# A change to a kernel

A Trainium2 kernel in raw Bass. Each change is traced through the code before it is run; then its result is given, and at the end why.

## The inputs

From the reference program:

~~~python
D_MODEL = 1024
BATCH = 1
SEQ = 512
DEPTH = 1
CHUNK = 64
BAND_CHUNKS = 9
ATTN_HEADS = 8
HEAD_DIM = 64
ATTN_WIDTH = ATTN_HEADS * HEAD_DIM
POOL_WINDOWS = (2, 4, 8, 16)
POOL_GROUPS = len(POOL_WINDOWS)
POOL_WIDTH = D_MODEL // 2
POOL_GROUP_DIM = POOL_WIDTH // POOL_GROUPS
MAX_REL_DIST = 256
N_REL = 2 * MAX_REL_DIST + 1
D_FF = 2816
CONV_WIDTH = 3
N_BRANCH = 2
IN_WIDTH = 3 * ATTN_WIDTH + POOL_WIDTH + N_BRANCH * D_MODEL
EPS = 1e-6
D_MIX = D_MODEL
D_PLE = 256
DA = D_MIX // 2
HA = 4
DA_V = DA // HA
DA_QK = DA_V // 2
DB = D_MIX - DA
HB = 16
DB_H = DB // HB
D_IN = 3 * DA + 3 * DB
GRID_W = 64
WIN_R = 8
WIN_C = 16
Q_COLS = 16
K_COLS = 32
ROPE_THETA = 10000.0
Q_BLOCK = 128
NEG = -1e30
N_GROUPS = 4
EXPERTS_PER_GROUP = 8
N_EXPERTS = N_GROUPS * EXPERTS_PER_GROUP
TOP_K = 2
D_EXPERT = 512
MOE_BLOCK = 128
_drawn_inputs = setup_inputs
def setup_inputs(seed=0):
    out = dict(first_inputs(seed))
    for name, value in second_inputs(seed + 1).items():
        if name != "x":
            out[name + "_2"] = value
    return out
def setup_inputs(seed=0):
    import zlib
    import numpy as np
    out = dict(_drawn_inputs(seed))
    spreads = {}
    factors = {'b_gate': 7.363,
     'rel_bias': 3.162,
     'conv_b': 3.314,
     'g_mix_2': 3.873,
     'g_qa_2': 4.955,
     'g_ka_2': 4.646,
     'lam_q1_2': 3.019,
     'g_sub_2': 5.012,
     'g_qb_2': 8.0,
     'g_kb_2': 8.0,
     'rpb_2': 5.716,
     'g_ffn_2': 3.219,
     'g_plg_2': 32.985,
     'g_ple_2': 35.725}
    for name, (base, spread) in spreads.items():
        noise = np.random.default_rng([zlib.crc32(name.encode()), seed]).standard_normal(out[name].shape)
        drawn = base * np.exp(spread * noise) if base else spread * noise
        out[name] = __import__('jax').numpy.asarray(drawn.astype(out[name].dtype))
    for name, factor in factors.items():
        out[name] = (out[name] * factor).astype(out[name].dtype)
    return out
~~~

## The kernel

This version passes the check below. Parts that the changes do not touch are left out, as marked.

~~~python
from collections import deque
from contextlib import ExitStack
import numpy as np
import concourse.bass as bass
from concourse import mybir
F32 = mybir.dt.float32
F32R = mybir.dt.float32r
I32 = mybir.dt.int32
ACT = mybir.ActivationFunctionType
ALU = mybir.AluOpType
AX = mybir.AxisListType.X
NTOK, D = 512, 1024
TT, KD = 4, 8
UNIT = 2048
NS = 4
NSPLIT = 3
# ... lines 17 to 19 left out
R0 = HT0 + 8192
# ... lines 21 to 29 left out
LAM0 = 0.8 - 0.6 * float(np.exp(0.0))
KB = [0, 8, 24, 32]
# ... lines 32 to 54 left out
def ffn_order():
    steps = [([0, 1, 2], [0, 1])]
    for n in range(1, 5):
# ... lines 58 to 64 stand in the diff
        keys += [("ap", i), ("ga", i), ("gb", i)]
# ... lines 66 to 82 left out
def stagger(count, steps, gap=3):
    for n in range(gap * (count - 1) + steps):
        for t in range(count):
            if 0 <= n - gap * t < steps:
                yield t, n - gap * t
class Psum:
    def __init__(self):
        self.filled, self.emptied, self.at, self.turn = [0] * 8, [0] * 8, {}, 0
    def put(self, key, banks=range(8), counted=True):
        b = banks[self.turn % len(banks)]
        self.turn += 1
        self.at[key] = (b, self.filled[b], self.emptied[b])
        self.filled[b] += counted
        self.emptied[b] += 1
class Steps:
    def __init__(self, sem):
        self.sem, self.n = sem, 0
    def mark(self, ins):
        ins.then_inc(self.sem, 1)
        self.n += 1
def build(nc, x_d, wd, w1_d, w3_d, w2_d, cols_d, rows_d, cst_d, wr_d, wpg_d, pT_d, tb_d, nb_d, out_d):
    with ExitStack() as ctx:
        def sb(name, shape, dt=F32):
            return ctx.enter_context(nc.sbuf_tensor(name, shape, dt))
        def sem(name):
            return ctx.enter_context(nc.semaphore(name))
        X = sb("X", [128, TT, D])
        cols = sb("cols", [128, NCOLS])
        rows = sb("rows", [128, NROWS])
        rowb = sb("rowb", [128, D])
# ... lines 113 to 120 left out
        def overlay(name, o, *shape, dt=F32R):
            with ExitStack() as s:
                if o:
                    s.enter_context(nc.sbuf_tensor(name + "_before", [128, o], F32))
                return s.enter_context(nc.sbuf_tensor(name, [128, *shape], dt))
# ... lines 126 to 131 stand in the diff
        ST = [overlay(f"ST{i}", A0 + 10240 + 512 * i, NTOK) for i in range(6)]
        YH, YL = ([overlay(f"{n}{i}", A0 + 13312 + o + 2048 * i, D) for i in range(3)] for n, o in (("YH", 0), ("YL", 1024)))
# ... lines 134 to 140 left out
        def col(name, i=0, n=1):
            o = COLS[name][0]
            return cols[:, o + i:o + i + n]
# ... lines 144 to 149 left out
        ident = con("ident")
        iota = con("iota")
        def mem(o, *shape):
            n = int(np.prod(shape))
            assert o + n <= M_SZ, (o, shape)
            v = M[:, o:o + n]
            if len(shape) == 2:
                v = v.rearrange("p (a b) -> p a b", a=shape[0])
            if len(shape) == 3:
                v = v.rearrange("p (a b c) -> p a b c", a=shape[0], b=shape[1])
            return v
        def region(o, *shape):
            return mem(R0 + o, *shape)
# ... lines 163 to 165 left out
        def stat(n=1):
            a = st[:, o_st[0]:o_st[0] + n]
            o_st[0] += n
            assert o_st[0] <= 1760
            return a
# ... lines 171 to 179 left out
        act_own, dve_own, pool_own = (Steps(sem(n)) for n in ("act_own", "dve_own", "pool_own"))
        n_sqrt, n_scaled, n_hi, n_keep_hi, n_keep_lo = (
            sem(n) for n in ("n_sqrt", "n_scaled", "n_hi", "n_keep_hi", "n_keep_lo"))
# ... lines 183 to 185 left out
        a_neg, a_exp, a_norm, a_pv, ya_hi = (sem(n) for n in ("a_neg", "a_exp", "a_norm", "a_pv", "ya_hi"))
# ... lines 187 to 193 stand in the diff
        o_sq, o_ms, o_sqrt, o_norm, o_hi = (sem(n) for n in ("o_sq", "o_ms", "o_sqrt", "o_norm", "o_hi"))
# ... lines 195 to 199 left out
        ps = Psum()
        six = range(6)
# ... lines 202 to 257 left out
        WOVEN = [(("h", 2 + n // 4, n % 4), j) for n in range(8) for j in range(2)] + [(("vb", f), j) for f in range(4) for j in range(2)]
        woven_by = [min(len(WOVEN), (3 * i + 4) // 2) for i in range(len(DIF) + 3)]
# ... lines 260 to 267 stand in the diff
                ps.put(("ds", i, 1), range(4))
# ... lines 269 to 273 left out
            if i in TURN_AT:
                for t in range(TT):
# ... lines 276 to 292 stand in the diff
                ps.put(("no", (i - 3) // 4), [6 + (i - 3) // 4 % 2], counted=False)
            if 2 <= i <= len(NBR) + 1:
# ... lines 295 to 304 left out
        for key in ("rlt", "rk"):
# ... lines 306 to 360 left out
        def claim(e, key):
            b, _, emptied = ps.at[key]
            if emptied:
                e.wait_ge(out_of[b], emptied)
            return bank[b], full[b]
        def filled(e, key):
            b, n, _ = ps.at[key]
            e.wait_ge(full[b], n + 1)
            return bank[b], out_of[b]
        def held(key):
            b = ps.at[key][0]
            return bank[b], out_of[b]
        def fills_of(key):
            return full[ps.at[key][0]]
        def taken(e, key):
            b, _, n = ps.at[key]
            e.wait_ge(out_of[b], n + 1)
        keys, NDENSE = unit_order()
        unit = {key: n for n, key in enumerate(keys)}
# ... lines 380 to 389 left out
        slot_of, slot_round, slot_after, last_in = {}, {}, {}, {}
        for n in range(NDENSE):
            b = n % NS if n < TWO else (n - TWO) % 2
# ... lines 393 to 400 stand in the diff
                n = to_place.popleft()
                slot_of[n], slot_after[n] = open_slots.popleft()
# ... lines 403 to 435 left out
        for g, (_, u) in enumerate(QK):
# ... lines 437 to 441 left out
        for key in [("in", 4), ("wo", 0), ("in2", 0), ("in2", 2), ("in2", 4)]:
# ... lines 443 to 459 left out
        def unit_read(e, key):
            by = read_by[key]
            if isinstance(by, int):
                e.wait_ge(w_used, by)
            else:
                b, n, _ = ps.at[by]
# ... lines 466 to 472 stand in the diff
        def split_bufs(n):
            if n < NDENSE:
                return w_hi[SPLIT_BUF[n]], w_lo[SPLIT_BUF[n]]
            return PH[plg_split[n] % 2], PL[plg_split[n] % 2]
        def split_act(e, n):
            hi, _ = split_bufs(n)
            unit_ready(e, n)
            e.activation(hi[:, :], slots[slot_of[n]], ACT.Copy).then_inc(split_hi_done, 1)
        def split_dve(e, n):
            hi, lo = split_bufs(n)
            e.wait_ge(split_hi_done, split_index(n) + 1)
            e.tensor_tensor(lo[:, :], slots[slot_of[n]], hi[:, :], ALU.subtract).then_inc(split_lo_done, 1)
        def next_split_act(e, key):
            unit_read(e, key)
            split_act(e, unit[key] + NSPLIT)
        def next_split_dve(e, key):
            split_dve(e, unit[key] + NSPLIT)
        def split_ready(e, key):
            e.wait_ge(split_lo_done, split_index(unit[key]) + 1)
        def parts(key, k):
            hi, lo = split_bufs(unit[key])
            return (v[:, :].rearrange("p (k n) -> p k n", k=k) for v in (hi, lo))
        FACC = region(6144, 4, 1024)
        XNT = area(8192, 8, 512)
        NORM_XS = ([region(8256 + 1024 * i, 1024) for i in range(4)], [region(1024 * i, 1024) for i in range(4)],
                   [FACC[:, t, :] for t in range(TT)], [region(o, 1024) for o in (5120, 8192, 9216)],
                   [area(1024 * i, 1024) for i in range(3)])
        GAIN = (region(4096, 1024), region(4096, 1024), region(12288, 1024), region(12288, 1024), rowb)
        GAIN_OF = ("mix_pre", "ffn_pre", "mix2", "ffn2", "plg")
        NORM_N = (0, 4, 8, None, 12)
        NORM_ST = [[[stat(), stat(), stat()] for _ in range(TT)] for _ in range(5)]
        eps = con("eps")
        def norm_xs(R, t):
            return NORM_XS[R][t % len(NORM_XS[R])]
# ... lines 507 to 511 left out
        def norm_act(e, R, t, s):
            ss, sq, r = NORM_ST[R][t]
            if s == 0:
# ... lines 515 to 524 left out
                e.activation(sq, ss, ACT.Sqrt, scale=1.0 / D, bias=eps).then_inc(n_sqrt, 1)
            if s == 3 and R != 3:
                for h in range(2):
                    b, _ = filled(e, ("n", R, t, h))
                    e.activation(HTH[ht_place(t, h)], b[:, :].rearrange("p (k n) -> p k n", k=4), ACT.Copy).then_inc(n_hi, 1)
            if s == 3 and R == 3:
                b, empties = filled(e, ("n", 3, t, 0))
                e.activation(XNT[ht_place(t, 0)], b[:, :].rearrange("p (k n) -> p k n", k=4), ACT.Copy).then_inc(empties, 1)
                filled(e, ("o2", 3, 1))
                e.activation(XSH[:, t, :], norm_xs(R, t), ACT.Copy).then_inc(n_keep_hi, 1)
        def norm_dve(e, R, t, s):
            ss, sq, r = NORM_ST[R][t]
            if s == 1:
                e.wait_ge(n_sqrt, 4 * R + t + 1)
                dve_own.mark(e.reciprocal(r, sq))
                e.wait_ge(d_gain, 16 * (R + 1))
                if t == 3 and R == 3:
                    e.wait_ge(n_keep_lo, 1)
                if t == 3 and R in (3, 4):
                    filled(e, ("n", R, 0, 1))
                e.wait_ge(dve_own.sem, dve_own.n)
                e.scalar_tensor_tensor(out=norm_xs(R, t), in0=X[:, t, :], scalar=r, in1=GAIN[R][:, :], op0=ALU.mult,
                                       op1=ALU.mult).then_inc(n_scaled, 1)
            if s == 4 and R != 3:
                for h in range(2):
                    b, empties = held(("n", R, t, h))
                    e.wait_ge(n_hi, 2 * (NORM_N[R] + t) + h + 1)
                    e.tensor_tensor(HTL[ht_place(t, h)], b[:, :].rearrange("p (k n) -> p k n", k=4), HTH[ht_place(t, h)],
                                    ALU.subtract).then_inc(empties, 1)
            if s == 3 and R == 3:
                b, empties = filled(e, ("n", 3, t, 1))
                e.tensor_copy(XNT[ht_place(t, 1)], b[:, :].rearrange("p (k n) -> p k n", k=4)).then_inc(empties, 1)
        def keep_pool(e, t, s):
            if s == 4:
                e.wait_ge(n_keep_hi, t + 1)
                e.tensor_tensor(XSL[:, t, :], norm_xs(3, t), XSH[:, t, :], ALU.subtract).then_inc(n_keep_lo, 1)
        def norm_pe(e, R, t):
            e.wait_ge(n_scaled, 4 * R + t + 1)
            for h in range(2):
                b, fills = claim(e, ("n", R, t, h))
                for k in range(4):
                    at = (4 * h + k) * 128
                    m = e.transpose(b[:, k * 128:(k + 1) * 128], norm_xs(R, t)[:, at:at + 128], ident)
                m.then_inc(fills, 1)
# ... lines 569 to 624 left out
        def gemm3_T(e, key, n0, out, fills, hi, lo, k0=0):
# ... lines 626 to 631 left out
        ht = [[v[:, k, :] for k in range(KD)] for v in (HTH, HTL)]
# ... lines 633 to 661 left out
        def evac_act(e, dst, key, scale=None):
            b, empties = filled(e, key)
            e.activation(dst, b[:, :], ACT.Copy, **({} if scale is None else {"scale": scale})).then_inc(empties, 1)
        def evac_dve(e, dst, key, scale=None):
            b, empties = filled(e, key)
            if scale is None:
                e.tensor_copy(dst, b[:, :]).then_inc(empties, 1)
            else:
                e.tensor_scalar(dst, b[:, :], scale, None, ALU.mult).then_inc(empties, 1)
        def load_dense(e, n):
            if slot_after[n] is not None:
                e.wait_ge(split_lo_done, slot_after[n] + 1)
            e.dma_start(slots[slot_of[n]], source(keys[n])).then_inc(w_ready[slot_of[n]], 16)
# ... lines 675 to 681 left out
        def load_row(e, name):
            o = BIG[name]
            e.dma_start(rowb[:, :], rows_d[:, o:o + D].to_broadcast([128, D])).then_inc(d_rowb, 16)
# ... lines 685 to 1137 left out
        QN = [region(10240 + 512 * i, 512) for i in range(5)]
        QB = [region(12288 + 512 * i, 512) for i in range(3)] + [rowb[:, 512 * i:512 * i + 512] for i in range(2)]
        T1 = [region(6144 + 512 * i, 512) for i in range(2)]
        T2 = [region(7168 + 512 * i, 512) for i in range(2)]
        QK_ST = [[stat(8) for _ in range(3)] for x in range(8)]
        QB_ST = [[stat(64) for _ in range(3)] for G in (2, 3)]
        ROPE = [rowb[:, 512 * i:512 * i + 512].rearrange("p (i t d) -> p i t d", i=2, t=TT) for i in range(2)]
        SPL = [SPLIT0 + 2 * UNIT * i for i in range(3)]
        vbJ, Vj = mem(SPL[0], 4, 4, 256), mem(SPL[1], 8, 512)
# ... lines 1147 to 1291 left out
        def qb_place(G, t):
# ... lines 1293 to 1307 stand in the diff
                e.wait_ge(h_rope, 8)
                for x in range(8):
                    filled(e, ("ht", x // 4, x % 4))
            if n >= 5:
                filled(e, ("ht", 2 + (n - 5) // 4, (n - 5) % 4))
# ... lines 1313 to 1318 stand in the diff
            e.wait_ge(h_sq, 9 + n)
            ss = QB_ST[G - 2][0]
            e.tensor_reduce(ss[:, 16 * t:16 * t + 16], SQ[0].rearrange("p (h d) -> p h d", h=16), AX, ALU.add).then_inc(h_ms, 1)
        def qb_root_act(e, G):
            ss, sq, r = QB_ST[G - 2]
            e.wait_ge(h_ms, 4 * G + 4)
            e.activation(sq, ss, ACT.Sqrt, scale=1.0 / 32, bias=eps).then_inc(h_sqrt, 1)
        def qb_scale_dve(e, G):
            ss, sq, r = QB_ST[G - 2]
            e.wait_ge(h_sqrt, 8 + G - 1)
            dve_own.mark(e.reciprocal(r, sq))
            e.wait_ge(dve_own.sem, dve_own.n)
            for t in range(TT):
                taken(e, ("h", G, t))
                q3 = qb_place(G, t).rearrange("p (h d) -> p h d", h=16)
                e.tensor_tensor(q3, q3, r[:, 16 * t:16 * t + 16].unsqueeze(2).to_broadcast([128, 16, 32]), ALU.mult).then_inc(h_qn, 1)
        OR = region(10240, 4, 512)
# ... lines 1336 to 1338 left out
        QM = [region(2048 * i, 4, 512) for i in range(2)]
        NB = [mem(SPL[2], 4, 3, 256), mem(2 * UNIT, 4, 3, 256)]
        lam = stat(6)
# ... lines 1342 to 1347 stand in the diff
            unit_read(e, ("in2", 11))
            load_nb(e, 0)
        def spread(e, hg):
            for hh in range(4):
                src = qbT[32 * hh:32 * hh + 32, hg, :].rearrange("p (r j c) -> p j r c", j=4, c=16)
                dst = QM[hg % 2][32 * hh:32 * hh + 32, hh, :].rearrange("p (j r c) -> p j r c", j=4, c=16)
                e.tensor_copy(dst, src).then_inc(q_spread, 1)
# ... lines 1355 to 1364 left out
        def dif_pe(e):
            for i in range(len(DIF) + 3):
# ... lines 1367 to 1388 left out
                if i >= 3:
# ... lines 1390 to 1396 left out
                    for k in range(4):
# ... lines 1398 to 1416 stand in the diff
                        e.wait_ge(d_mx, 2 * i + s + 1)
# ... lines 1418 to 1422 left out
                        e.activation(E[i % 3], b[:, :], ACT.Exp, bias=nm[:, s:s + 1], accum_out=rs[:, s:s + 1]).then_inc(empties, 1)
                if 2 <= i <= len(DIF) + 1:
# ... lines 1425 to 1437 stand in the diff
                if i >= 3 and DIF[i - 3][1] == 3:
                    h = DIF[i - 3][0]
# ... lines 1440 to 1450 stand in the diff
                                       lam[:, i:i + 1]).then_inc(lam_dot, 1)
            e.wait_ge(lam_exp, 1)
# ... lines 1453 to 1458 stand in the diff
                    for s in range(2):
                        b, _ = filled(e, ("ds", i, s))
                        e.tensor_reduce(nm[:, s:s + 1], b[:, :], AX, ALU.max, negate=True).then_inc(d_mx, 1)
                if 1 <= i <= len(DIF):
# ... lines 1463 to 1470 left out
                    dve_own.mark(e.tensor_scalar(E2[j % 3], E2[j % 3], rr[:, 2:3], None, ALU.mult))
# ... lines 1472 to 1485 stand in the diff
                    b, empties = held(("do", h))
                    e.tensor_copy(OR[:, :, h * 128:(h + 1) * 128],
# ... lines 1488 to 1500 stand in the diff
        catR = [v[:, :, :].rearrange("p f (r c) -> p f r c", c=64) for v in (HTH, HTL)]
        def nbr_sp(e):
            taken(e, ("do", 3))
            load_nb(e, 1)
            for hg in (2, 3):
                load_dense(e, NDENSE - 4 + hg)
                for hp in range(2):
                    taken(e, ("ns", 4 * hg - 5, hp))
                load_nb(e, hg)
        def nbr_pool(e):
            for hg in (2, 3):
# ... lines 1512 to 1537 stand in the diff
                        for f in range(4):
                            taken(e, ("oa", f))
                    b, fills = claim(e, ("o2a", t, h))
                    split_ready(e, ("out2", 2 * h))
                    gemm3_rows(e, ("out2", 2 * h), 0, t, b).then_inc(fills, 1)
                if i >= 3:
                    hg, j = NBR[i - 3]
# ... lines 1545 to 1558 left out
                if 2 <= i <= len(NBR) + 1:
                    e.wait_ge(n_norm, i - 1)
                    for half in range(2):
                        b, fills = claim(e, ("nt", i - 2, half))
                        for g in range(4):
# ... lines 1564 to 1569 stand in the diff
            if i >= 3:
# ... lines 1571 to 1574 left out
        def nbr_act(e):
            taken(e, ("do", 3))
# ... lines 1577 to 1599 stand in the diff
                    for jj in range(4):
                        b, _ = held(("no", hg))
                        e.activation(catR[0][:, 4 + hg, :, 16 * jj:16 * jj + 16],
                                     b[:, jj * 128:(jj + 1) * 128].rearrange("p (r c) -> p r c", c=16),
                                     ACT.Copy).then_inc(no_hi, 1)
# ... lines 1605 to 1612 left out
        def nbr_score_dve(e, i):
            hg, j = NBR[i]
# ... lines 1615 to 1625 left out
            for hp in range(2):
# ... lines 1627 to 1648 stand in the diff
                    e.wait_ge(n_exp, 4 * i)
# ... lines 1650 to 1666 stand in the diff
                    hg = NBR[i - 3][0]
                    e.wait_ge(no_hi, 4 * hg + 4)
# ... lines 1669 to 1674 left out
        def out2_pe(e):
            for hg in range(4):
                taken(e, ("no", hg))
            for t in range(TT):
                for h in range(2):
                    split_ready(e, ("out2", 2 * h + 1))
                    b, fills = claim(e, ("o2", t, h))
# ... lines 1682 to 1693 stand in the diff
            b, empties = filled(e, (name, t, h))
            e.tensor_tensor(dst, b[:, :], dst, ALU.add).then_inc(empties, 1)
        def out2_dve(e):
# ... lines 1697 to 1703 stand in the diff
                norm_dve(e, 3, t, s)
        def out2_pool(e):
            taken(e, ("no", 3))
            e.wait_ge(n_pv, len(NBR))
            load_gain(e, 3)
            for t, s in stagger(TT, 5, 3):
                keep_pool(e, t, s)
        def expert_loads(e):
            for n in range(NDENSE, len(keys)):
                before = slot_after[n]
                if before == "nbr":
                    taken(e, ("ns", len(NBR) - 1, 1))
                    e.wait_ge(n_exp, 4 * len(NBR))
                    e.wait_ge(n_pv, len(NBR))
# ... lines 1718 to 1749 left out
        def route_logits_pe(e, t):
            if t == 0:
                e.wait_ge(d_wr, 16)
            b, fills = claim(e, ("rl", t))
            for h in range(2):
                taken(e, ("n", 3, t, h))
            for k in range(KD):
                m = e.matmul(b[0:36, 0:128], wr[:, k, :], XNT[:, k, t * 128:(t + 1) * 128], start=(k == 0), stop=(k == KD - 1))
            m.then_inc(fills, 1)
# ... lines 1759 to 1868 left out
        PL_ST = [[stat(2), stat(), stat(), stat(), stat()] for _ in range(TT)]
# ... lines 1870 to 1998 left out
        def moe_dve(e):
            for what, i, *half in MOE:
# ... lines 2001 to 2037 left out
                if what == "scatter":
                    for t in (2 * half[0], 2 * half[0] + 1):
                        for h in range(2):
                            dst = X[:, t, h * 512:(h + 1) * 512]
# ... lines 2042 to 2049 left out
        def ple_dve(e, t):
            ss2, ss, ms, sq, r = PL_ST[t]
# ... lines 2052 to 2054 left out
            e.tensor_scalar(ms, ss, 1.0 / D, EPS, ALU.mult, ALU.add).then_inc(pl_ms, 1)
# ... lines 2056 to 2058 left out
            for h in range(2):
                b, empties = held(("pl", t, h))
                e.scalar_tensor_tensor(out=PN[:, t, h * 512:(h + 1) * 512], in0=b[:, :], scalar=r,
                                       in1=rowb[:, h * 512:(h + 1) * 512], op0=ALU.mult, op1=ALU.mult).then_inc(empties, 1)
        def moe_pool(e):
            e.wait_ge(h_rope, 8)
            load_row(e, "ple")
            for what, i, *half in MOE:
                if what == "gather":
                    e.wait_ge(m_s, i + 1)
                    if i == 0:
# ... lines 2070 to 2224 left out
        sem(n) for n in ("o_init", "o_load", "o_own", "o_sel", "o_gath", "o_xe", "o_hid", "o_silu", "o_hd", "o_turn", "o_hT",
                         "o_second", "o_y", "o_scat", "o_add"))
# ... lines 2227 to 2234 left out
        for w, src in zip((wA, wB, wC), w_d):
# ... lines 2236 to 2242 left out
        for src, dst in ((RK, rc), (W32, wc)):
# ... lines 2244 to 2410 left out
def kernel(**inputs):
# ... lines 2412 to 2415 left out
    for name, a in _layout({k: np.asarray(v) for k, v in inputs.items()}).items():
        a = np.ascontiguousarray(a)
        arrays[f"in_{name}"] = a
        args.append(nc.dram_tensor(f"in_{name}", a.shape, mybir.dt.from_np(a.dtype), kind="ExternalInput").ap())
# ... lines 2420 to 2423 left out
~~~

## The check

Each version is built for the chip and then run in the instruction-level simulator with its race detector on. The run must end, and the outputs must be finite and agree with the reference within bounds. A version can fail by a data race, a semaphore race, a deadlock, NaN or inf, wrong values, a read of memory that it has not written, or a refusal by the build. The simulator fills memory that was never written with NaN and refuses most reads of bytes that still belong to an earlier tile.

## Change 1, to the kernel above

~~~diff
--- before.py
+++ after.py
@@ -58,7 +58,7 @@
         steps.append(([2 * n + 1, 2 * n + 2], [2 * n, 2 * n + 1] if n < 4 else [8]))
     steps.append(([], [9, 10]))
     return steps
-OUT2 = (0, 2, 3, 1)
+OUT2 = (0, 2, 1, 3)
 def unit_order():
     keys = [("in", i) for i in range(8)]
     for i in range(4):
@@ -126,6 +126,8 @@
         HTH, HTL = overlay("HTH", HT0, KD, NTOK), overlay("HTL", HT0 + 4096, KD, NTOK)
         w_hi = [overlay(f"w_hi{i}", SPLIT0 + 2 * UNIT * i, UNIT) for i in range(NSPLIT)]
         w_lo = [overlay(f"w_lo{i}", SPLIT0 + 2 * UNIT * i + UNIT, UNIT) for i in range(NSPLIT)]
+        w_hi.append(overlay("w_hi3", R0, UNIT))
+        w_lo.append(overlay("w_lo3", R0 + 6144, UNIT))
         AH, AL = overlay("AH", R0, NATILE, NTOK), overlay("AL", R0 + NATILE * NTOK, NATILE, NTOK)
         XSH, XSL = overlay("XSH", A0, TT, D), overlay("XSL", A0 + 4096, TT, D)
         S = overlay("S", A0 + 8192, TT, 4 * C)
@@ -187,7 +189,7 @@
         mixed, mt_hi, mt_lo = sem("mixed"), sem("mt_hi"), sem("mt_lo")
         f_c1, f_gelu, f_prod, f_hi, f_lo = (sem(n) for n in ("f_c1", "f_gelu", "f_prod", "f_hi", "f_lo"))
         h_sq, h_ms, h_sqrt, h_rope, h_qn = (sem(n) for n in ("h_sq", "h_ms", "h_sqrt", "h_rope", "h_qn"))
-        gq_done, lam_dot, lam_exp = sem("gq_done"), sem("lam_dot"), sem("lam_exp")
+        gq_done, gs_done, lam_dot, lam_exp = sem("gq_done"), sem("gs_done"), sem("lam_dot"), sem("lam_exp")
         d_mx, d_w, d_pv = sem("d_mx"), sem("d_w"), sem("d_pv")
         q_spread, n_neg, n_exp, n_norm, n_pv, no_hi = (
             sem(n) for n in ("q_spread", "n_neg", "n_exp", "n_norm", "n_pv", "no_hi"))
@@ -260,8 +262,9 @@
         WOVEN_AT = [WOVEN[woven_by[i - 1] if i else 0:woven_by[i]] for i in range(len(DIF) + 3)]
         DONE_AT = [[key for key, j in at if j] for at in WOVEN_AT]
         done_in = {key: i for i, at in enumerate(DONE_AT) for key in at}
-        TURN_AT = {done_in["h", G, 3] + 2: G for G in (2, 3)}
-        VJ_AT = {16: range(0, 3), 17: range(3, 6), 18: range(6, 8)}
+        ROOT_AT, TURN_AT = {5: 2, 13: 3}, {6: 2, 16: 3}
+        SPLIT_AT = {5: 6, 8: 7, 11: 8}
+        OA_EARLY, NBR_FROM = {17: 0, 18: 1}, 17
         for i in range(len(DIF) + 3):
             if i < len(DIF):
                 ps.put(("ds", i, 0), range(4))
@@ -276,17 +279,23 @@
                     ps.put(("ht", TURN_AT[i], t), range(4))
             if i >= 3 and (i - 3) % 4 == 0:
                 ps.put(("do", (i - 3) // 4), [6 + (i - 3) // 4 % 2], counted=False)
-            for v in VJ_AT.get(i, ()):
-                ps.put(("vj", v), (4, 5))
+            if i in OA_EARLY:
+                ps.put(("oa", OA_EARLY[i]), (4, 5))
+            if i == NBR_FROM:
+                for hp in range(2):
+                    ps.put(("ns", 0, hp), (4, 5))
         NBR = [(hg, j) for hg in range(4) for j in range(4)]
-        OA_AT = {1: (0, 1), 2: (2, 3)}
-        O2A_AT = {i: (n % 4, n // 4) for n, i in enumerate((3, 5, 6, 8, 10, 12, 13, 15))}
+        OA_AT = {0: 2, 2: 3}
+        VJ_AT = {0: range(0, 4), 1: range(4, 8)}
+        O2A_AT = {i: (n % 4, n // 4) for n, i in enumerate((4, 6, 8, 10, 14, 16, 17, 18))}
         for i in range(len(NBR) + 3):
-            if i < len(NBR):
+            if 0 < i < len(NBR):
                 for hp in range(2):
                     ps.put(("ns", i, hp), six)
-            for h in OA_AT.get(i, ()):
-                ps.put(("oa", h), six)
+            for v in VJ_AT.get(i, ()):
+                ps.put(("vj", v), six)
+            if i in OA_AT:
+                ps.put(("oa", OA_AT[i]), six)
             if i in O2A_AT:
                 ps.put(("o2a", *O2A_AT[i]), six)
             if i >= 3 and (i - 3) % 4 == 0:
@@ -393,8 +402,8 @@
             slot_of[n], slot_round[n], slot_after[n] = b, rounds[b], last_in.get(b)
             rounds[b] += 1
             last_in[b] = n
-        open_slots = deque([(slot_of[n], n) for n in (NDENSE - 2, NDENSE - 1)] + [(i, "nbr") for i in (2, 3, 7, 9, 10, 11, 6)]
-                           + [(i, "out2") for i in (8, 4, 5)])
+        open_slots = deque([(slot_of[n], n) for n in (NDENSE - 2, NDENSE - 1)] + [(i, "nbr") for i in (2, 3, 9, 11, 6)]
+                           + [(i, "out2") for i in (7, 10, 8, 4, 5)])
         to_place = deque(range(NDENSE, len(keys)))
         def place():
             while open_slots and to_place:
@@ -466,7 +475,7 @@
                 e.wait_ge(full[b], n + 1)
         def unit_ready(e, n):
             e.wait_ge(w_ready[slot_of[n]], 16 * (slot_round[n] + 1))
-        SPLIT_BUF = [n % NSPLIT for n in range(69)] + [0, 0, 2, 0]
+        SPLIT_BUF = [n % NSPLIT for n in range(69)] + [0, 2, 0, 3]
         plg_split = {unit["plg", i]: i for i in range(4)}
         def split_index(n):
             return n if n < NDENSE else NDENSE + plg_split[n]
@@ -1293,15 +1302,6 @@
             return QB[(4 * (G - 2) + t) % 5]
         def woven_act(e, key):
             b, empties = filled(e, key)
-            if key[0] == "vb":
-                f = key[1]
-                if f == 0:
-                    unit_read(e, ("in2", 9))
-                b4 = b[:, :].rearrange("p (r c) -> p r c", c=64)
-                for j in range(4):
-                    a = e.activation(vbJ[:, f, j, :].rearrange("p (r c) -> p r c", c=32), b4[:, :, KB[j]:KB[j] + 32], ACT.Copy)
-                a.then_inc(empties, 1)
-                return
             _, G, t = key
             n = 4 * (G - 2) + t
             if n == 0:
@@ -1313,6 +1313,22 @@
             e.wait_ge(h_ms, 8 + n)
             e.activation(SQ[0], b[:, :], ACT.Square).then_inc(h_sq, 1)
             e.activation(qb_place(G, t), b[:, :], ACT.Copy).then_inc(empties, 1)
+        def vb_parts(e, key):
+            b, empties = filled(e, key)
+            unit_read(e, ("in2", 9))
+            b4 = b[:, :].rearrange("p (r c) -> p r c", c=64)
+            for j in range(4):
+                yield vbJ[:, key[1], j, :].rearrange("p (r c) -> p r c", c=32), b4[:, :, KB[j]:KB[j] + 32], j == 3, empties
+        def vb_act(e, key):
+            for dst, src, last, empties in vb_parts(e, key):
+                a = e.activation(dst, src, ACT.Copy)
+                if last:
+                    a.then_inc(empties, 1)
+        def vb_dve(e, key):
+            for dst, src, last, empties in vb_parts(e, key):
+                a = e.tensor_copy(dst, src)
+                if last:
+                    a.then_inc(empties, 1)
         def woven_dve(e, key):
             _, G, t = key
             n = 4 * (G - 2) + t
@@ -1342,6 +1358,7 @@
         lam_t = [stat(64), stat(64)]
         DIF_ST = [[stat(2), stat(2), stat(3)] for _ in DIF]
         OA_ST = [stat(16) for _ in range(3)]
+        gs_ = stat()
         def load_nb(e, hg):
             e.dma_start(NB[hg % 2], nb_d[hg, :, :].rearrange("p (h j k) -> p h j k", h=4, j=3)).then_inc(d_nb[hg % 2], 16)
         def dif_sp(e):
@@ -1398,19 +1415,50 @@
                         m = e.matmul(held(("do", h))[0][:, qt * 128:(qt + 1) * 128], WT[(i - 3) % 3][:, k * 128:(k + 1) * 128],
                                      Va[:, k, h * 128:(h + 1) * 128], start=(k == 0), stop=(k == 3))
                     m.then_inc(d_pv, 1)
-                for v in VJ_AT.get(i, ()):
-                    b, fills = claim(e, ("vj", v))
-                    if v == 0:
-                        for f in range(4):
-                            taken(e, ("vb", f))
-                    for f in range(4):
-                        m = e.transpose(b[:, f * 128:(f + 1) * 128], vbJ[:, f, v // 2, v % 2 * 128:(v % 2 + 1) * 128], ident)
-                    m.then_inc(fills, 1)
+                if i in OA_EARLY:
+                    oa_pe(e, OA_EARLY[i])
+                if i == NBR_FROM:
+                    nbr_scores_pe(e, 0)
+        def oa_pe(e, h):
+            b, fills = claim(e, ("oa", h))
+            e.wait_ge(o_norm, h + 1)
+            for t in range(TT):
+                m = e.transpose(b[:, t * 128:(t + 1) * 128], OR[:, t, h * 128:(h + 1) * 128], ident)
+            m.then_inc(fills, 1)
+        def oa_root_act(e, hs):
+            ss, sd, r = OA_ST
+            at = slice(4 * hs[0], 4 * hs[-1] + 4)
+            e.wait_ge(o_ms, hs[-1] + 1)
+            e.activation(sd[:, at], ss[:, at], ACT.Sqrt, scale=1.0 / 128, bias=eps).then_inc(o_sqrt, 1)
+        def oa_scale_dve(e, n, hs):
+            ss, sd, r = OA_ST
+            at = slice(4 * hs[0], 4 * hs[-1] + 4)
+            e.wait_ge(o_sqrt, n + 1)
+            dve_own.mark(e.reciprocal(r[:, at], sd[:, at]))
+            for h in hs:
+                taken(e, ("do", h))
+            e.wait_ge(dve_own.sem, dve_own.n)
+            for h in hs:
+                o3 = OR[:, :, h * 128:(h + 1) * 128]
+                e.tensor_tensor(o3, o3, r[:, 4 * h:4 * h + 4].unsqueeze(2).to_broadcast([128, 4, 128]), ALU.mult).then_inc(o_norm, 1)
+        def oa_hi_act(e, h):
+            b, _ = filled(e, ("oa", h))
+            if h == 0:
+                filled(e, ("vb", 3))
+                e.wait_ge(gs_done, 1)
+            e.activation(HTH[:, h, :], b[:, :], ACT.Copy, scale=gs_).then_inc(o_hi, 1)
+        def oa_lo_dve(e, h):
+            b, empties = held(("oa", h))
+            e.wait_ge(o_hi, h + 1)
+            e.scalar_tensor_tensor(out=HTL[:, h, :], in0=b[:, :], scalar=gs_, in1=HTH[:, h, :], op0=ALU.mult,
+                                   op1=ALU.subtract).then_inc(empties, 1)
         def dif_act(e):
             e.wait_ge(lam_dot, 2)
             e.activation(lam[:, 2:4], lam[:, 0:2], ACT.Exp).then_inc(lam_exp, 1)
             e.wait_ge(split_lo_done, TWO)
             for i in range(len(DIF) + 3):
+                if i == 5:
+                    next_split_act(e, ("in2", SPLIT_AT[i]))
                 if i < len(DIF):
                     nm, rs, rr = DIF_ST[i]
                     for s, E in enumerate((E1, E2)):
@@ -1425,13 +1473,15 @@
                     if i >= 5:
                         e.wait_ge(d_pv, i - 4)
                     evac_act(e, WT[(i - 2) % 3], ("dt", i - 2))
-                for G in (2, 3):
-                    if i == done_in["h", G, 3] + 1:
-                        for u in ((6, 7), (8,))[G - 2]:
-                            next_split_act(e, ("in2", u))
-                        qb_root_act(e, G)
+                if i in ROOT_AT:
+                    qb_root_act(e, ROOT_AT[i])
                 for key in DONE_AT[i]:
-                    woven_act(e, key)
+                    if key[0] == "h":
+                        woven_act(e, key)
+                    elif key[1] % 2 == 0:
+                        vb_act(e, key)
+                if i in SPLIT_AT and i > 5:
+                    next_split_act(e, ("in2", SPLIT_AT[i]))
                 if i in TURN_AT:
                     for t in range(TT):
                         qk_turn_act(e, 4 * TURN_AT[i] + t)
@@ -1440,11 +1490,12 @@
                     e.wait_ge(d_pv, i - 2)
                     e.wait_ge(o_ms, h)
                     e.activation(SQ[1], held(("do", h))[0][:, :], ACT.Square).then_inc(o_sq, 1)
-                for v in VJ_AT.get(i, ()):
-                    if v % 2 == 0:
-                        evac_act(e, Vj[:, v, :], ("vj", v))
-            filled(e, ("vj", 7))
-            split_act(e, unit["out2", 0])
+                if i == 16:
+                    oa_root_act(e, (0, 1, 2))
+                if i == 18:
+                    oa_root_act(e, (3,))
+                if i in OA_EARLY:
+                    oa_hi_act(e, OA_EARLY[i])
         def dif_dve(e):
             for i, (a_, b_) in enumerate((("lq1", "lk1"), ("lq2", "lk2"))):
                 e.tensor_tensor_reduce(lam_t[i], row(a_), row(b_), 1.0, 0.0, ALU.mult, ALU.add,
@@ -1453,6 +1504,7 @@
             dve_own.mark(e.tensor_tensor(lam[:, 4:5], lam[:, 2:3], lam[:, 3:4], ALU.subtract))
             e.wait_ge(dve_own.sem, dve_own.n)
             dve_own.mark(e.tensor_scalar(lam[:, 5:6], lam[:, 4:5], LAM0, None, ALU.add))
+            e.tensor_scalar(gs_, col("g_sub"), 1.0 - LAM0, None, ALU.mult).then_inc(gs_done, 1)
             for i in range(len(DIF) + 3):
                 if i < len(DIF):
                     nm, rs, rr = DIF_ST[i]
@@ -1472,14 +1524,17 @@
                     e.wait_ge(dve_own.sem, dve_own.n)
                     e.scalar_tensor_tensor(out=E1[j % 3], in0=E1[j % 3], scalar=rr[:, 0:1], in1=E2[j % 3], op0=ALU.mult,
                                            op1=ALU.subtract).then_inc(d_w, 1)
-                for G in (2, 3):
-                    if i == done_in["h", G, 3] + 1:
-                        for u in ((6, 7), (8,))[G - 2]:
-                            next_split_dve(e, ("in2", u))
-                        qb_scale_dve(e, G)
+                if i in SPLIT_AT:
+                    next_split_dve(e, ("in2", SPLIT_AT[i]))
+                if i in ROOT_AT:
+                    qb_scale_dve(e, ROOT_AT[i])
                 for key in DONE_AT[i]:
                     if key[0] == "h":
                         woven_dve(e, key)
+                    elif key[1] % 2:
+                        vb_dve(e, key)
+                if i == 16:
+                    oa_scale_dve(e, 0, (0, 1, 2))
                 if i >= 3 and DIF[i - 3][1] == 3:
                     h = DIF[i - 3][0]
                     e.wait_ge(o_sq, h + 1)
@@ -1488,13 +1543,12 @@
                                   b[:, :].rearrange("p (q d) -> p q d", q=4)).then_inc(empties, 1)
                     e.tensor_reduce(OA_ST[0][:, 4 * h:4 * h + 4], SQ[1].rearrange("p (q d) -> p q d", q=4), AX,
                                     ALU.add).then_inc(o_ms, 1)
-                for v in VJ_AT.get(i, ()):
-                    if v % 2:
-                        evac_dve(e, Vj[:, v, :], ("vj", v))
-            split_dve(e, unit["out2", 0])
-        gs_ = stat()
-        N_SC = [mem(3 * UNIT + 1024, 4, 256), region(4096, 4, 256)]
-        N_P = [region(5120, 4, 256), region(12288, 4, 256), rowb[:, :].rearrange("p (a b) -> p a b", a=4)]
+                if i == 18:
+                    oa_scale_dve(e, 1, (3,))
+                if i in OA_EARLY:
+                    oa_lo_dve(e, OA_EARLY[i])
+        N_SC = [region(12288, 4, 256), region(4096, 4, 256)]
+        N_P = [rowb[:, :].rearrange("p (a b) -> p a b", a=4), region(5120, 4, 256), mem(3 * UNIT + 1024, 4, 256)]
         N_PT = [spare[:, :].rearrange("p (a b) -> p a b", a=8), region(10240, 8, 128)]
         NBR_ST = [[stat(4) for _ in range(4)] for _ in NBR]
         k4 = kbT.rearrange("p f (r c) -> p f r c", c=64)
@@ -1512,26 +1566,32 @@
                 for hp in range(2):
                     filled(e, ("ns", 4 * hg - 5, hp))
                 spread(e, hg)
+        def nbr_scores_pe(e, i):
+            hg, j = NBR[i]
+            e.wait_ge(q_spread, 4 * hg + 4)
+            if i == 0:
+                for t in range(TT):
+                    taken(e, ("ht", 3, t))
+            for hp in range(2):
+                b, fills = claim(e, ("ns", i, hp))
+                for hh in (2 * hp, 2 * hp + 1):
+                    m = e.matmul(b[:, hh % 2 * 256:hh % 2 * 256 + 256], QM[hg % 2][:, hh, 128 * j:128 * j + 128],
+                                 k4[:, hg, :, KB[j]:KB[j] + 32], start=True, stop=True)
+                m.then_inc(fills, 1)
         def nbr_pe(e):
             for i in range(len(NBR) + 3):
-                if i < len(NBR):
-                    hg, j = NBR[i]
-                    e.wait_ge(q_spread, 4 * hg + 4)
-                    if i == 0:
-                        for t in range(TT):
-                            taken(e, ("ht", 3, t))
-                    for hp in range(2):
-                        b, fills = claim(e, ("ns", i, hp))
-                        for hh in (2 * hp, 2 * hp + 1):
-                            m = e.matmul(b[:, hh % 2 * 256:hh % 2 * 256 + 256], QM[hg % 2][:, hh, 128 * j:128 * j + 128],
-                                         k4[:, hg, :, KB[j]:KB[j] + 32], start=True, stop=True)
-                        m.then_inc(fills, 1)
-                for h in OA_AT.get(i, ()):
-                    b, fills = claim(e, ("oa", h))
-                    e.wait_ge(o_norm, h + 1)
-                    for t in range(TT):
-                        m = e.transpose(b[:, t * 128:(t + 1) * 128], OR[:, t, h * 128:(h + 1) * 128], ident)
+                if 0 < i < len(NBR):
+                    nbr_scores_pe(e, i)
+                for v in VJ_AT.get(i, ()):
+                    b, fills = claim(e, ("vj", v))
+                    if v == 0:
+                        for f in range(4):
+                            taken(e, ("vb", f))
+                    for f in range(4):
+                        m = e.transpose(b[:, f * 128:(f + 1) * 128], vbJ[:, f, v // 2, v % 2 * 128:(v % 2 + 1) * 128], ident)
                     m.then_inc(fills, 1)
+                if i in OA_AT:
+                    oa_pe(e, OA_AT[i])
                 if i in O2A_AT:
                     t, h = O2A_AT[i]
                     if t == h == 0:
@@ -1564,6 +1624,7 @@
                             m = e.transpose(b[:, g * 128:(g + 1) * 128], N_P[(i - 2) % 3][:, g, half * 128:(half + 1) * 128],
                                             ident)
                         m.then_inc(fills, 1)
+        O2_SPLIT = {2: 0, 12: 2, 13: 1, 15: 3}
         def nbr_exp_act(e, i):
             mx, nm, rs, rr = NBR_ST[i]
             e.wait_ge(n_neg, i + 1)
@@ -1577,23 +1638,19 @@
             for i in range(len(NBR) + 3):
                 if i < len(NBR):
                     nbr_exp_act(e, i)
-                if i == 0:
-                    ss, sd, r = OA_ST
-                    e.wait_ge(o_ms, 4)
-                    e.activation(sd, ss, ACT.Sqrt, scale=1.0 / 128, bias=eps).then_inc(o_sqrt, 1)
-                for h in OA_AT.get(i, ()):
-                    b, _ = filled(e, ("oa", h))
-                    e.activation(HTH[:, h, :], b[:, :], ACT.Copy, scale=gs_).then_inc(o_hi, 1)
-                if i == 9:
-                    unit_read(e, ("out2", 0))
-                    split_act(e, unit["out2", 2])
-                if i == 14:
-                    taken(e, ("ns", 11, 0))
-                    taken(e, ("ns", 11, 1))
-                    split_act(e, unit["out2", 3])
-                if i == len(NBR) + 1:
-                    unit_read(e, ("out2", 2))
-                    split_act(e, unit["out2", 1])
+                for v in VJ_AT.get(i, ()):
+                    if v % 2 == 0:
+                        evac_act(e, Vj[:, v, :], ("vj", v))
+                if i in OA_AT:
+                    oa_hi_act(e, OA_AT[i])
+                if i in O2_SPLIT:
+                    filled(e, {2: ("vj", 7), 12: ("ns", 11, 1), 13: ("o2a", 3, 0), 15: ("ns", 11, 1)}[i])
+                    if i >= 12:
+                        for hp in range(2):
+                            taken(e, ("ns", 11, hp))
+                    if i == 15:
+                        e.wait_ge(q_spread, 16)
+                    split_act(e, unit["out2", O2_SPLIT[i]])
                 if i >= 3 and NBR[i - 3][1] == 3:
                     hg = NBR[i - 3][0]
                     e.wait_ge(n_pv, i - 2)
@@ -1627,22 +1684,9 @@
                 taken(e, ("ns", i, hp))
             e.tensor_scalar(nm, mx, -1.0, None, ALU.mult).then_inc(n_neg, 1)
         def nbr_dve(e):
-            dve_own.mark(e.tensor_scalar(gs_, col("g_sub"), 1.0 - LAM0, None, ALU.mult))
-            taken(e, ("do", 3))
             for i in range(len(NBR) + 3):
                 if i < len(NBR):
                     nbr_score_dve(e, i)
-                if i == 0:
-                    ss, sd, r = OA_ST
-                    e.wait_ge(o_sqrt, 1)
-                    dve_own.mark(e.reciprocal(r, sd))
-                    for h in range(4):
-                        taken(e, ("do", h))
-                    e.wait_ge(dve_own.sem, dve_own.n)
-                    for h in range(4):
-                        o3 = OR[:, :, h * 128:(h + 1) * 128]
-                        e.tensor_tensor(o3, o3, r[:, 4 * h:4 * h + 4].unsqueeze(2).to_broadcast([128, 4, 128]),
-                                        ALU.mult).then_inc(o_norm, 1)
                 if 1 <= i <= len(NBR):
                     mx, nm, rs, rr = NBR_ST[i - 1]
                     P = N_P[(i - 1) % 3]
@@ -1650,17 +1694,13 @@
                     dve_own.mark(e.reciprocal(rr, rs))
                     e.wait_ge(dve_own.sem, dve_own.n)
                     e.tensor_tensor(P, P, rr.unsqueeze(2).to_broadcast([128, 4, 256]), ALU.mult).then_inc(n_norm, 1)
-                for h in OA_AT.get(i, ()):
-                    b, empties = held(("oa", h))
-                    e.wait_ge(o_hi, h + 1)
-                    e.scalar_tensor_tensor(out=HTL[:, h, :], in0=b[:, :], scalar=gs_, in1=HTH[:, h, :], op0=ALU.mult,
-                                           op1=ALU.subtract).then_inc(empties, 1)
-                if i == 9:
-                    split_dve(e, unit["out2", 2])
-                if i == 14:
-                    split_dve(e, unit["out2", 3])
-                if i == len(NBR) + 1:
-                    split_dve(e, unit["out2", 1])
+                for v in VJ_AT.get(i, ()):
+                    if v % 2:
+                        evac_dve(e, Vj[:, v, :], ("vj", v))
+                if i in OA_AT:
+                    oa_lo_dve(e, OA_AT[i])
+                if i in O2_SPLIT:
+                    split_dve(e, unit["out2", O2_SPLIT[i]])
                 if i in O2A_AT:
                     out2_add(e, "o2a", *O2A_AT[i])
                 if i >= 3 and NBR[i - 3][1] == 3:
@@ -1682,12 +1722,16 @@
                     gemm3_rows(e, ("out2", 2 * h + 1), 4, t, b).then_inc(fills, 1)
                 if t == 2:
                     norm_pe(e, 3, 0)
-            for t in range(1, TT):
-                norm_pe(e, 3, t)
-                route_logits_pe(e, t - 1)
-            route_logits_pe(e, 3)
+            norm_pe(e, 3, 1)
+            norm_pe(e, 3, 2)
+            for t in range(2):
+                route_logits_pe(e, t)
+            norm_pe(e, 3, 3)
+            for t in range(2, TT):
+                route_logits_pe(e, t)
+        NORM3 = [(0, 0), (0, 1), (1, 0), (1, 1), (0, 3), (2, 0), (2, 1), (1, 3), (3, 0), (2, 3), (3, 1), (3, 3)]
         def out2_act(e):
-            for t, s in stagger(TT, 5, 3):
+            for t, s in NORM3:
                 norm_act(e, 3, t, s)
         def out2_add(e, name, t, h):
             dst = X[:, t, h * 512:(h + 1) * 512]
@@ -1697,7 +1741,7 @@
             for t in range(TT):
                 for h in range(2):
                     taken(e, ("o2a", t, h))
-            for t, s in stagger(TT, 5, 3):
+            for t, s in NORM3:
                 if s == 0:
                     for h in range(2):
                         out2_add(e, "o2", t, h)
~~~

### Trace

1. The hunks, in diff order.
- `OUT2` swaps its last two entries.
- New overlays: `w_hi3` at R0 and `w_lo3` at R0+6144.
- New semaphore `gs_done`.
- Put schedule for the dif loop: `ROOT_AT`, `TURN_AT`, `SPLIT_AT`. `vj` leaves; `oa` 0 and 1 plus `("ns", 0, hp)` enter on banks `(4, 5)`.
- Put schedule for the nbr loop: `vj` in trips 0 and 1, `oa` 2 and 3, new `O2A_AT`, `ns` from trip 1 on.
- `open_slots` is reordered. `SPLIT_BUF` ends `[0, 2, 0, 3]`.
- `vb` evacuation is divided between ACT (even f) and DVE (odd f).
- `gs_` moves earlier; new helpers `oa_pe`, `oa_root_act`, `oa_scale_dve`, `oa_hi_act`, `oa_lo_dve`.
- `dif_pe`, `dif_act` and `dif_dve` take the early oa work; `dif_pe` also takes the first neighbour scores.
- `N_SC` and `N_P` change places.
- nbr functions: `nbr_scores_pe`, `O2_SPLIT`; the old oa blocks and one `taken(e, ("do", 3))` on DVE go.
- `out2_pe` reorders norms and logits; `NORM3` replaces `stagger`.

2. Split order and buffers. NDENSE is 69 + 4 = 73. Units 69..72 are now out2 0, 2, 1, 3, and `O2_SPLIT = {2: 0, 12: 2, 13: 1, 15: 3}` visits them in that order, so `split_hi_done` and `split_lo_done` stay in index order. Does out2 0 in buffer 0 overwrite `vbJ` too early? ACT first runs `filled` on `("vj", 7)`, and that fill follows every transpose that reads `vbJ`. Closed. Buffer 3 high covers R0..R0+2048, which is `QM[0]`. Its last readers are the hg 2 scores, i = 8..11, and ACT waits for `("ns", 11, 1)` and for `q_spread` 16. Closed.

3. Woven work. `woven_by` is 2, 3, 5, 6, 8, 9, 11, 12, 14, 15, 17, 18, 20, 21, 23, 24. The last h of G = 2 (index 7) finishes at step 4, and of G = 3 (index 15) at step 10. `vb` 0..3 finish at steps 11, 12, 14, 15. Roots at 5 and 13 and turns at 6 and 16 come after their data. `vb_parts` keeps `unit_read(e, ("in2", 9))` on both engines before buffer 0 is written. That holds.

4. `gs_` and `HTH`. Who writes `gs_` before ACT reads it as scale? DVE does, with `.then_inc(gs_done, 1)`, and `oa_hi_act` waits `gs_done` 1 at h = 0. DVE reads it after `o_hi`, which follows ACT's wait. `HTH` is overwritten only after `filled(e, ("vb", 3))`, the last woven entry. As for legality, `gs_` is a [128,1] column, a scalar form both engines accept.

5. Head statistics. `do` for head h is evacuated at step 4h + 6: 6, 10, 14, 18. `oa_root_act(e, (0, 1, 2))` at step 16 waits `o_ms` 3, reached at 14. At step 18 ACT waits `o_ms` 4 after issuing the square DVE needs, then DVE waits `o_sqrt` 2. No cycle arises inside this group.

6. The new bank traffic at the end of dif, with 16 blocks and steps 0..18. The puts are:
- step 17: `ps.put(("oa", 0), (4, 5))`, then `ps.put(("ns", 0, 0), (4, 5))` and `ps.put(("ns", 0, 1), (4, 5))`;
- step 18: `ps.put(("oa", 1), (4, 5))`.

`put` picks `banks[self.turn % len(banks)]` and adds one to `turn`. With nothing between them, the two ns puts take turns T and T+1, hence both banks, 4 and 5, in some order. Whatever the parity at step 18, `oa` 1 gets a bank whose latest occupant is `ns(0, 0)` or `ns(0, 1)`. The puts for `ds`, `dt` and `do` do not remove an occupant from bank 4 or 5.

7. What does PE wait for at step 18? `oa_pe(e, 1)` begins with `claim(e, ("oa", 1))`, which does `e.wait_ge(out_of[b], emptied)`. `emptied` was recorded after the ns put on that bank had added one, so the wait needs the evacuation of that ns tile. Is there an escape through `counted`? It affects only `filled`; `emptied[b] += 1` is unconditional.

8. Who empties `ns(0, hp)`? `nbr_score_dve(e, 0)` is the consumer; its body is partly left out, but its hp loop runs `taken(e, ("ns", i, hp))` before `n_neg`. It is called from `nbr_dve`, `if i < len(NBR): nbr_score_dve(e, i)`, trip 0. The diff moves the PE half of trip 0 into `dif_pe` through `nbr_scores_pe(e, 0)`, yet adds no DVE or ACT counterpart to `dif_dve` or `dif_act`. ACT's `nbr_exp_act` waits `n_neg`, so it cannot free the bank first. GPSIMD cannot read PSUM, as the Trainium skill's PSUM page says.

9. Can DVE reach `nbr_dve` while PE waits? `dif_dve` at step 18 ends with `oa_lo_dve(e, OA_EARLY[18])`, meaning h = 1, which runs `e.wait_ge(o_hi, 2)`. `o_hi` gets its second increment from `oa_hi_act(e, 1)` in `dif_act` step 18, and that starts with `filled(e, ("oa", 1))`. This fill is the `m.then_inc(fills, 1)` at the end of `oa_pe(e, 1)`, behind the claim of step 7. The loop is:
- PE: claim of `oa` 1 needs `ns(0, hp)` emptied;
- DVE: emptying ns 0 lies behind `oa_lo_dve(1)`, which needs `o_hi` 2;
- ACT: `o_hi` 2 needs `oa` 1 filled;
- PE: filling `oa` 1 needs the claim.

The Trainium skill's PSUM page gives the VectorE and ScalarE queues as strict FIFO, so a later instruction cannot pass the blocked wait.

10. Could `oa` 0 be stuck as well? Its claim at step 17 needs an earlier tile on bank 4 or 5, and its own evacuation is in step 17 of ACT and DVE. It progresses, and if it shares a bank with an ns tile, that ns claim merely waits for `oa_lo_dve(0)`. The stall is therefore at step 18, on every schedule. The calls joining dif to nbr are left out; the names and the shared counters put dif first.

11. Remaining places, briefly. `N_SC[0]` at region 12288 follows the QB transposes, since ns 0 is issued after `taken` on `("ht", 3, t)`. `N_PT[1]` overlaps OR, but nt 1 is issued at nbr trip 3, after oa 3 at trip 2. The final order moves only norm 2 ahead of logits 0; in `NORM3`, (0,3) precedes (3,1), so `n_keep_lo` 1 is available. No fault appears there.

12. Weighing: the only fault found is the cycle of steps 6 to 9, and it does not depend on timing. Values, buffers and scalar operands traced clean, and the stop comes before any output is stored. The forecast is a hang with PE waiting on `out_of` of bank 4 or 5 at dif step 18, DVE on `o_hi`, and ACT on that bank's fill.

Verdict before the run: it deadlocks (chance of passing: 4 in 100).

### Result

The version deadlocked.

~~~text
DeadlockException: Deadlock detected!
simulate(): machine quiescent with 7 timeline(s) still parked — deadlock:
  Core 0: PE waits for ACT, ACT waits for PE.
  The program has branches, so an instruction said to be still to come may never run.
  Core 0: PE is stuck at I-9888 (EventSemaphore, just before kernel.py:1426): out_of5 (Sem113) is 38 and must be >= 39. ACT I-2143 (Activation, kernel.py:673) would add 1, but comes 14 instructions after I-2124, where ACT is stuck; 46 more instructions would add to it.
  Core 0: ACT is stuck at I-2124 (Activation, kernel.py:1449): full5 (Sem105) is 39 and must be >= 40. PE I-9892 (Matmult, kernel.py:1426) would add 1, but comes 4 instructions after I-9888, where PE is stuck; 45 more instructions would add to it.
  Core 0: PL is stuck at I-873 (EventSemaphore, just before kernel.py:1371): full2 (Sem102) is 52 and must be >= 55. PE I-9922 (Matmult, kernel.py:1426) would add 1, but comes 27 instructions after I-9888, where PE is stuck; 45 more instructions would add to it.
  Core 0: SP is stuck at I-201 (DMACopy, kernel.py:683): split_lo_done (Sem130) is 69 and must be >= 70. DVE I-4165 (TensorTensor, kernel.py:493) would add 1, but comes 44 instructions after I-4106, where DVE is stuck; 7 more instructions would add to it.
  Core 0: DVE is stuck at I-4106 (TensorScalarPtr, kernel.py:1453): o_hi (Sem200) is 1 and must be >= 2. ACT I-2124 (Activation, kernel.py:1449) would add 1, but ACT is stuck at it; 2 more instructions would add to it.
~~~

## Trying a fix

Trace steps 6 to 9 found this cycle. PE's `out_of5` at 38 of 39 is the claim of `oa` 1, ACT's `full5` at 39 of 40 is its fill, and DVE's `o_hi` at 1 of 2 is `oa_lo_dve(1)`. The first score puts must follow `oa` 1.

~~~diff
--- before.py
+++ after.py
@@ -265,5 +265,5 @@
         ROOT_AT, TURN_AT = {5: 2, 13: 3}, {6: 2, 16: 3}
         SPLIT_AT = {5: 6, 8: 7, 11: 8}
-        OA_EARLY, NBR_FROM = {17: 0, 18: 1}, 17
+        OA_EARLY, NBR_FROM = {17: 0, 18: 1}, 18
         for i in range(len(DIF) + 3):
             if i < len(DIF):
~~~

Both the put schedule and `dif_pe` handle `OA_EARLY` before `NBR_FROM`, so at step 18 `oa` 1 no longer claims a bank holding a neighbour score. The score claims then wait only for evacuations inside the dif loop. The number of puts is unchanged, so later turns keep their banks, and the scores move later, which adds no overlap. The risk is a second fault in left-out lines, likely the order of norm and logits claims. Chance of passing: 84 in 100.

The patched version deadlocked.

~~~text
DeadlockException: Deadlock detected!
simulate(): machine quiescent with 5 timeline(s) still parked — deadlock:
  Core 0: SP waits for DVE, DVE waits for SP.
  The program has branches, so an instruction said to be still to come may never run.
  Core 0: SP is stuck at I-206 (DMACopy, kernel.py:683): split_lo_done (Sem130) is 70 and must be >= 71. DVE I-4355 (TensorTensor, kernel.py:493) would add 1, but comes 13 instructions after I-4339, where DVE is stuck; 6 more instructions would add to it.
  Core 0: DVE is stuck at I-4339 (EventSemaphore, just before kernel.py:1679): d_nb1 (Sem145) is 16 and must be >= 32. SP I-209 (DMACopy, kernel.py:1363) would add 16, but comes 2 instructions after I-206, where SP is stuck.
[cut]
~~~

### A second try, on top of the first

The first fault is gone: DVE is now in the neighbour loop, where a second cycle shows that the first one hid. The printed message is cut after DVE. DVE has `d_nb1` at 16 of 32, likely in `nbr_score_dve(12)`: `load_nb` 1 gave 16 and `load_nb` 3 owes the rest. SP has `split_lo_done` at 70 of 71: `load_dense` of unit 72 reuses the slot of unit 70, `("out2", 2)`, and stands ahead of `load_nb(e, 3)`. `O2_SPLIT` moved that split from trip 9 to trip 12, after the scores of trip 12. Buffer 2 holds `NB[0]` until `ns` 11 is emptied, so trip 9 cannot return. The repair has to free the table load from the split; putting it ahead of `load_dense` in `nbr_sp` keeps the new split trips.

~~~diff
--- before.py
+++ after.py
@@ -1558,8 +1558,8 @@
             load_nb(e, 1)
             for hg in (2, 3):
-                load_dense(e, NDENSE - 4 + hg)
                 for hp in range(2):
                     taken(e, ("ns", 4 * hg - 5, hp))
                 load_nb(e, hg)
+                load_dense(e, NDENSE - 4 + hg)
         def nbr_pool(e):
             for hg in (2, 3):
~~~

`load_nb(e, 3)` now waits only for `ns` 7, so trip 12 can score and then split unit 70. That releases the load of unit 72, which is first split at trip 15; unit 71 loads after `ns` 3 and is split at trip 13. Every load keeps its own wait, and no count changes. The risk is a later fault, likely in the reordered norm and logits claims of `out2_pe`, or an overlap in left-out lines. Chance of passing: 82 in 100.

The patched version passed the check.

The patched version passed, which confirms that both cycles are gone; it was not run on a chip. The patches cure them. They give up issuing the scores ahead of `oa` 1 and loading units 71 and 72 ahead of the `ns` waits. No run tested the second patch alone. "must follow `oa` 1" is too strong: giving `oa` 1 a bank outside 4 and 5 would likely do. "has to free" is too strong: splitting at trip 11 would likely do. "now waits only for `ns` 7" is too narrow: in the SP queue `load_nb(e, 3)` also stands behind the wait for `ns` 3 and behind the load of unit 71, which waits for the split of unit 69 at trip 2. The table wait's line is left out, so its place in trip 12 is inferred from the counts in the message.

## Why change 1 failed

By `put` and `claim`, a claim waits for every earlier occupant of its bank, so each release must not lie behind the claim. Before the change, the scores were filled and emptied in the neighbour loop.

By `nbr_sp`, a table load must not stand behind a weight load that waits for a split which those tables' own scores precede. The trip-9 split, in buffer 0, protected this.

A chip would hang too: these are plain semaphore waits, and the Trainium skill's PSUM page calls ScalarE and VectorE queues strict FIFO.

The trace in hindsight. The forecast of a hang at dif step 18 was right, and steps 6 to 9 decided it. The message settles the bank as 5.

Step 11 does not name `nbr_sp` among the remaining places, and step 12 calls the cycle the only fault found, although a second deadlock was there. Step 2 checked the order and the buffers of the out2 splits, but not the slot reload behind them in `nbr_sp`. The run of the first try showed that second deadlock, at the tables for hg 3; the patched version passed with the table load first.

To carry over. When a tile's fill moves into an earlier phase while its consumer stays in the next, check each later claim on its banks in the earlier phase against the engine queue that must empty it. When a split moves later, check what stands behind its slot's reload on the DMA issuing queue.
